# A change to a kernel

A Trainium2 kernel in Tile for eight cores. Each change is traced through the code before it is run; then its result is given, and at the end why.

## The inputs

From the reference program:

~~~python
D_MODEL = 1024
BATCH = 1
SEQ = 512
DEPTH = 2
N_EVEN = (DEPTH + 1) // 2
N_ODD = DEPTH // 2
MIX_WIDTH = D_MODEL
EPS = 1e-6
HG_DIM = 128
HG_WIDTH = MIX_WIDTH // 2
HG_HEADS = HG_WIDTH // HG_DIM
DA_HEAD_DIM = 64
DA_V_DIM = 2 * DA_HEAD_DIM
DA_WIDTH = MIX_WIDTH - HG_WIDTH
DA_HEADS = DA_WIDTH // DA_V_DIM
DA_QK_WIDTH = DA_HEADS * 2 * DA_HEAD_DIM
Q_BLOCK = 128
GLA_HEADS = 4
GLA_DK = MIX_WIDTH // 2 // GLA_HEADS
GLA_DV = MIX_WIDTH // GLA_HEADS
GLA_GATE_RANK = 16
GLA_TAU = 16.0
CHUNK = 64
N_GROUPS = 4
EXPERTS_PER_GROUP = 4
N_EXPERTS = N_GROUPS * EXPERTS_PER_GROUP
TOP_K = 2
D_EXPERT = D_MODEL // 2
EVEN_SIZES = (HG_WIDTH, HG_WIDTH, HG_WIDTH, HG_WIDTH, DA_QK_WIDTH, DA_QK_WIDTH, DA_WIDTH)
EVEN_IN = 3584
ODD_SIZES = (GLA_HEADS * GLA_DK, GLA_HEADS * GLA_DK, GLA_HEADS * GLA_DV, MIX_WIDTH, GLA_GATE_RANK)
ODD_IN = 3088
kernel_name = 'hybrid_hgrn2_diffattn_gla_hmoe'
~~~

The reference program's inputs, by name, type and shape, before any split over the cores:

~~~text
x: bfloat16 [1, 512, 1024]
attn_norm: bfloat16 [2, 1024]
ffn_norm: bfloat16 [2, 1024]
even_w_in: bfloat16 [1, 1024, 3584]
even_w_out: bfloat16 [1, 1024, 1024]
hg_lb_logits: bfloat16 [1, 512]
hg_o_norm: bfloat16 [1, 128]
da_q_norm: bfloat16 [1, 64]
da_k_norm: bfloat16 [1, 64]
da_lambda: bfloat16 [1, 4, 64]
da_subln: bfloat16 [1, 128]
odd_w_in: bfloat16 [1, 1024, 3088]
gla_w_alpha: bfloat16 [1, 16, 512]
gla_b_alpha: bfloat16 [1, 512]
gla_o_norm: bfloat16 [1, 256]
odd_w_out: bfloat16 [1, 1024, 1024]
moe_w_group: bfloat16 [2, 1024, 4]
moe_b_group: bfloat16 [2, 4]
moe_w_router: bfloat16 [2, 4, 1024, 4]
moe_b_router: bfloat16 [2, 4, 4]
moe_w_gate: bfloat16 [2, 16, 1024, 512]
moe_w_up: bfloat16 [2, 16, 1024, 512]
moe_w_down: bfloat16 [2, 16, 512, 1024]
~~~

## The kernel

This version passes the check below. Parts that the changes do not touch are left out, as marked.

~~~python
import numpy as np
import concourse.bass as bass
from concourse import mybir
import ml_dtypes
F32 = mybir.dt.float32
BF = mybir.dt.bfloat16
I32 = mybir.dt.int32
AF = mybir.ActivationFunctionType
OP = mybir.AluOpType
AX = mybir.AxisListType
# ... lines 11 to 16 stand in the diff
    every = ("core_a", "core_b", "hbm")
    return {
        "moe_w_gate": (None, every, None, None),
        "moe_w_up": (None, every, None, None),
        "moe_w_down": (None, every, None, None),
    }
def _constants():
    i = np.arange(128)
    ident = np.eye(128, dtype=np.float32)
    ones = np.ones((128, 128), np.float32)
# ... lines 27 to 32 stand in the diff
    scan[:, [0, 128]] = 0.0
# ... lines 34 to 41 stand in the diff
        self.tc, self.nc, self.ins, self.out = tc, tc.nc, ins, outs[0]
    def dbg(self, name, ap):
        if DBG is not None:
            DBG(name, ap)
    def ps(self, dtype=F32, cols=512):
        return self.psum.tile([128, cols], dtype, tag="ps", name="ps")
    def act(self, out, in_, func, **kw):
        return self.nc.scalar.activation(out, in_, func, **kw)
    def rsqrt(self, out, in_, scale):
        self.act(out, in_, AF.Ln, bias=self.eps[:], scale=scale)
# ... lines 52 to 59 left out
    def after(self, inst, dep, sync=True):
        kind = mybir.DependencyClass.Sync if sync else mybir.DependencyClass.NoSync
        self.tc.add_manual_dep(inst.ins, dep.ins.name, mybir.DependencyInfo(kind, mybir.DependencyReason.DATA), reason="order")
    def warm(self, n):
# ... lines 64 to 66 left out
        ps = self.ps()
        for _ in range(n):
            t = nc.tensor.matmul(ps[:], lhsT=self.ident_b, rhs=self.cbf[:, 0:512], start=True, stop=True)
            self.tc.add_manual_dep(t.ins, last.name, info, reason="order")
            last = t.ins
    def setup(self):
        nc, ins = self.nc, self.ins
        nc.scalar.preload_act_table_set("natural_log_exp_and_others")
        cst, cbf, masks = _constants()
        cst_d = nc.inline_tensor(cst, name="cst_f32")
        cbf_d = nc.inline_tensor(cbf, name="cst_bf")
        msk_d = nc.inline_tensor(masks, name="cst_msk")
        P, mix = self.persist, self.mix
        self.eps = P.tile([128, 1], F32, name="eps")
        nc.vector.memset(self.eps[:], EPS)
        self.cst = P.tile([128, cst.shape[1]], F32, name="cst")
        self.cbf = P.tile([128, cbf.shape[1]], BF, name="cbf")
# ... lines 84 to 90 stand in the diff
        self.xtok = mix.tile([128, 4, 1024], BF, tag="xtok", name="xtok")
        x = ins["x"][0]
        da(out=self.cbf[:], in_=cbf_d[:, :])
        for a in range(4):
            d(out=self.xtok[:, a, :], in_=x[128 * a : 128 * a + 128, :])
        self.cols = P.tile([128, 8], BF, name="cols")
        self.wn = P.tile([128, 8], F32, name="wn")
        da(out=self.cols[:], in_=ins["attn_norm"][0].rearrange("(k p) -> p k", p=128))
        nc.gpsimd.tensor_copy(self.wn[:], self.cols[:])
        self.win0 = mix.tile([128, 8, 576], BF, tag="win0", name="win0")
        self.load_win(0, self.win0)
        d(out=self.cst[:], in_=cst_d[:, :])
        self.qk_b = P.tile([128, 1], BF, name="qk_b")
        d(out=self.qk_b[0:64, :], in_=ins["da_q_norm"][0].unsqueeze(1))
        d(out=self.qk_b[64:128, :], in_=ins["da_k_norm"][0].unsqueeze(1))
# ... lines 106 to 116 left out
        for h in range(2):
            for a in range(4):
                d(out=self.xo[64 * h + 16 * a : 64 * h + 16 * a + 16, :], in_=xs[bass.ds(pid, 1), a, :, 512 * h : 512 * h + 512].rearrange("o t d -> (o t) d"))
# ... lines 120 to 122 left out
        for l in range(2):
# ... lines 124 to 127 left out
            self.wf.append(rows(f"wf{l}", (w[0:512], w[512:1024]), 512))
# ... lines 129 to 135 left out
            self.wrb.append(wb)
            self.brb.append(bb)
# ... lines 138 to 147 left out
    def prepare(self):
# ... lines 149 to 163 left out
        self.xa = P.tile([128, 512], F32, name="xa")
# ... lines 165 to 204 left out
        self.wg, self.wu, self.wd = [], [], []
# ... lines 206 to 214 left out
    def input_norm(self):
        nc, mx = self.nc, self.mix
        xT = self.persist.tile([128, 2, 8, 512], BF, tag="H", name="xT")
        ss, rr = mx.tile([128, 4], F32, name="ss0"), mx.tile([128, 4], F32, name="rr0")
        def square(a):
            junk = mx.tile([128, 1024], BF, tag="junk", name="junk")
# ... lines 221 to 240 left out
    def spread(self, rr):
        nc, mx = self.nc, self.mix
# ... lines 243 to 247 left out
        self.rr = rr
# ... lines 249 to 253 left out
        for n, (k, hl) in enumerate(self.order):
# ... lines 255 to 258 left out
        ps = self.ps()
        for i, (k, hl) in enumerate(self.order):
# ... lines 261 to 263 left out
        for i, (k, hl) in enumerate(self.order):
            self.nc.tensor.matmul(out, lhsT=self.wcols(hl, k, off, m), rhs=self.tok(hl, k, 0, 4), start=(i == 0), stop=(i == 15))
    def gla(self, q, k, lf, v, dv, emit):
        nc, mx = self.nc, self.mix
        def t(name, shape=(128, 256), bufs=1):
            return mx.tile(list(shape), F32, tag=name, name=name, bufs=bufs)
# ... lines 270 to 309 left out
        def fill(n, zk, zq):
# ... lines 311 to 315 left out
            for hf in range(2):
                nc.vector.copy_predicated(dst[:, 2 * hf : 2 * hf + 2, :], self.msk[:, n : n + 1, :].to_broadcast([128, 2, 128]), pz[hf][:, 0:256].rearrange("p (b i) -> p b i", b=2))
        def blocks():
            pa, pb, pc = self.ps(), self.ps(), self.ps()
            up = qe[64:128, 0:128], qx[64:128, 0:128]
            jobs = [(0, 1, ke[0:64, 0:128], qe[0:64, 128:256], pa[:, 0:128]), (2, 3, ke[64:128, 0:128], qe[64:128, 128:256], pc[:, 0:128])]
            jobs += [(j, 2 + i, kx[64:128, 128 * j : 128 * j + 128], up[i], pb[:, 256 * j + 128 * i : 256 * j + 128 * i + 128]) for j in range(2) for i in range(2)]
            for n, (j, i, lhsT, rhs, o) in enumerate(jobs):
                nc.tensor.matmul(o, lhsT=lhsT, rhs=rhs, start=True, stop=True)
                blk[j, i] = off[:, n, :]
            self.act(off[:, 0, :], pa[:, 0:128], AF.Copy)
            self.act(off[:, 1, :], pc[:, 0:128], AF.Copy)
            self.act(off[:, 2:6, :].rearrange("p b i -> p (b i)"), pb[:], AF.Copy)
# ... lines 329 to 348 left out
    def mixer0(self):
        nc, mx = self.nc, self.mix
        us = self.us = mx.tile([128, 4, 2, 192], F32, tag="us", name="us")
        pqk, pf, pq = self.ps(), self.ps(), self.ps()
        self.full(128, 128, pqk[:])
        self.packed(64, pf)
        self.spread(self.rr1)
        self.packed(0, pq)
        def t(name, cols=256, tag=None):
            return mx.tile([128, cols], F32, tag=tag or name, name=name)
        self.qkw = mx.tile([128, 1], F32, name="qkw")
        nc.gpsimd.tensor_scalar(self.qkw[0:64, :], self.qk_b[0:64, :], 0.125, None, OP.mult)
        nc.gpsimd.tensor_copy(self.qkw[64:128, :], self.qk_b[64:128, :])
        qk, sq, rs, qn, kn = t("qk", 512), t("sq", 512), t("rs", 512), mx.tile([64, 512], F32, name="qn"), mx.tile([64, 512], F32, name="kn")
        nc.vector.tensor_tensor(qk[:], pqk[:], self.rbc[:], OP.mult)
        self.act(sq[:], qk[:], AF.Square)
        pss = self.ps()
        nc.tensor.matmul(pss[:], lhsT=self.bd, rhs=sq[:], start=True, stop=True)
        self.rsqrt(rs[:], pss[:], 1.0)
        nc.vector.scalar_tensor_tensor(kn[:], qk[64:128, :], self.qkw[64:128, :], rs[64:128, :], OP.mult, OP.mult)
        nc.vector.scalar_tensor_tensor(qn[:], qk[0:64, :], self.qkw[0:64, :], rs[0:64, :], OP.mult, OP.mult)
        ff, af, u, L, t1, k, g2, lf = (t(n) for n in ("ff", "af", "u", "L", "t1", "k", "g2", "lf"))
        nc.vector.tensor_tensor(ff[:], pf[:, 0:256], self.rbp[:], OP.mult)
        self.act(af[:], ff[:], AF.Abs)
        self.act(u[:], af[:], AF.Exp, scale=-1.0)
        self.act(L[:], u[:], AF.Ln, bias=1.0)
        nc.gpsimd.tensor_scalar(g2[:], ff[:], 0.0, -20.0, OP.min, OP.max)
        nc.vector.tensor_tensor(lf[:], g2[:], L[:], OP.subtract)
        nc.vector.scalar_tensor_tensor(t1[:], ff[:], 0.0, L[:], OP.max, OP.add)
# ... lines 378 to 382 left out
        P = mx.tile([128, 4, 512], F32, tag="xtok", name="P")
        PT = mx.tile([128, 4, 512], F32, name="PT")
        mx_, rsum, rinv = mx.tile([128, 4], F32, name="mx_"), mx.tile([128, 4], F32, name="rsum"), mx.tile([128, 4], F32, name="rinv")
        v, gr, ge = mx.tile([128, 4, 256], F32, name="v"), mx.tile([128, 4, 64], F32, name="gr"), mx.tile([128, 4, 64], F32, name="ge")
        def scores(i):
            n = 128 * (i + 1)
            ps = self.ps()
            nc.tensor.matmul(ps[:, 0:n], lhsT=qn[:, 128 * i : n], rhs=kn[:, 0:n], start=True, stop=False)
            nc.tensor.matmul(ps[:, 128 * i : n], lhsT=self.ident_b, rhs=self.neg_b, start=False, stop=True)
            nc.vector.tensor_reduce(mx_[:, i : i + 1], ps[:, 0:n], AX.X, OP.max, negate=True)
            self.act(P[:, i, 0:n], ps[:, 0:n], AF.Exp, bias=mx_[:, i : i + 1], accum_out=rsum[:, i : i + 1])
            nc.vector.reciprocal(rinv[:, i : i + 1], rsum[:, i : i + 1])
        def values(i):
            n = 128 * (i + 1)
            pt = self.ps()
            for j in range(i + 1):
                nc.tensor.transpose(pt[:, 128 * j : 128 * j + 128], P[:, i, 128 * j : 128 * j + 128], self.ident)
            if i % 2:
                nc.vector.tensor_copy(PT[:, i, 0:n], pt[:, 0:n])
            else:
                self.act(PT[:, i, 0:n], pt[:, 0:n], AF.Copy)
        def output(i):
            po = self.ps()
            for j in range(i + 1):
                nc.tensor.matmul(po[:, 0:128], lhsT=PT[:, i, 128 * j : 128 * j + 128], rhs=v[:, j, 128:256], start=(j == 0), stop=(j == i))
            self.act(us[:, i, 1, 0:128], po[:, 0:128], AF.Copy, scale=rinv[:, i : i + 1])
        def rows(a):
            ps = self.rows_proj(a, 256, 320)
            nc.vector.tensor_scalar(v[:, a, :], ps[:, 0:256], self.rr[:, a : a + 1], None, OP.mult)
            self.act(gr[:, a, :], ps[:, 256:320], AF.Copy, scale=self.rr[:, a : a + 1])
        def emit(i, ps):
            self.act(us[:, i, 0, 0:128], ps[:, 0:128], AF.Copy)
# ... lines 415 to 436 left out
    def mixer1(self):
        nc, mx = self.nc, self.mix
        us = self.us = mx.tile([128, 4, 2, 192], F32, tag="us", name="us")
        def t(name, cols=256):
            return mx.tile([128, cols], F32, name=name)
# ... lines 442 to 487 left out
    def owner(self, l):
        nc, mx, tc = self.nc, self.mix, self.tc
# ... lines 490 to 492 left out
        with tc.collective(replica_groups=GROUPS, shared_outs=[U], sems=2) as cc:
            n1 = 128 if l == 0 else 192
            jobs = [(1, 0, 4, n1), (0, 0, 2, 192), (0, 2, 4, 192)] if l == 0 else [(1, 0, 2, 192), (0, 0, 2, 192), (1, 2, 4, 192), (0, 2, 4, 192)]
            for c, a0, a1, n in jobs:
                cc.remote_dma_broadcast_einops(U[64 * c + 16 * a0 : 64 * c + 16 * a1, :, 0:n], self.us[:, a0:a1, c, 0:n], remote_sem=cc.sems[0],
                                               rearrange="R (S t) a f -> S (a t) R f", sizes={"a": a1 - a0, "t": 16})
            cc.wait_inc(cc.sems[0], 16 * len(jobs), acquire=[U])
        def t(name, cols=512):
            return mx.tile([128, cols], F32, tag="o_" + name, name=name)
        V = U.rearrange("p (h two) f -> p h two f", two=2)
        c, junk, cn, ss = big[:, 1536:2048], tmp[:, 0:512], tmp[:, 512:1024], t("ss", 4)
# ... lines 504 to 536 left out
        po = self.ps()
# ... lines 538 to 547 left out
    def rms_factor(self):
        nc, W = self.nc, self.work
        junk = W.tile([128, 512], F32, tag="rj", name="rj")
        ss = W.tile([128, 1], F32, tag="rss", name="rss")
        nc.vector.scalar_tensor_tensor(junk[:], self.xa[:], 1.0, self.xa[:], OP.mult, OP.mult, accum_out=ss[:])
        ps = self.ps()
        nc.tensor.matmul(ps[:, 0:1], lhsT=self.pair, rhs=ss[:], start=True, stop=True)
        rs = W.tile([128, 1], F32, tag="rs1", name="rs1")
        self.rsqrt(rs[:], ps[:, 0:1], 1.0 / 1024.0)
        return rs
    def transposed(self, h):
        nc = self.nc
        ps = self.ps()
        for c in range(4):
            nc.tensor.transpose(ps[:, 128 * c : 128 * c + 128], h[:, 128 * c : 128 * c + 128], self.ident)
        return ps
    def route(self, l, rs, hr):
        nc, W = self.nc, self.work
        def s(name, n, p=64, dt=F32):
            return W.tile([p, n], dt, tag=name, name=name)
        pl = self.ps()
        for i in range(8):
            dh, c = divmod(i, 4)
            nc.tensor.matmul(pl[0:64, 0:20], lhsT=hr[:, c, 64 * dh : 64 * dh + 64], rhs=self.wr[l][:, i, :], start=(i == 0), stop=(i == 7))
        lg = s("lg", 20)
        nc.vector.scalar_tensor_tensor(lg[:], pl[0:64, 0:20], rs[0:64, :], self.br[l][:], OP.mult, OP.add)
        gl, la = lg[:, 0:4], lg[:, 4:20].rearrange("p (g e) -> p g e", g=4)
        ng, eg, sg, pen, el, m8, d, ex, sel, den, comb = (s(n, z) for n, z in (
            ("ng", 1), ("eg", 4), ("sg", 1), ("pen", 4), ("el", 16), ("m8", 8), ("d", 16), ("ex", 16), ("sel", 16), ("den", 1), ("comb", 16)))
        nc.vector.tensor_reduce(ng[:], gl, AX.X, OP.max, negate=True)
        self.act(eg[:], gl, AF.Exp, bias=ng[:], accum_out=sg[:])
        nc.vector.tensor_scalar(pen[:], gl, ng[:], 0.0, OP.add, OP.is_lt)
        nc.vector.scalar_tensor_tensor(el[:].rearrange("p (g e) -> p g e", g=4), pen[:].unsqueeze(2).to_broadcast([64, 4, 4]), -1e30, la, OP.mult, OP.add)
        nc.vector.max(m8[:], el[:])
        nc.vector.tensor_scalar(d[:], el[:], m8[:, 0:1], None, OP.subtract)
# ... lines 583 to 586 left out
        nc.vector.tensor_scalar(comb[:], sel[:], den[:], sg[:], OP.mult, OP.mult)
        return comb
    def one_hot(self, S, pos):
        for a in range(4):
            for e in range(2):
                self.nc.vector.tensor_scalar(S[:, a, e, :], self.iota_b[:, 0:CAP], pos[:, a, e : e + 1], None, OP.is_equal)
    def gather(self, xg, S, H, n):
        nc, C = self.nc, CAP
        for kk in range(4):
            ps = self.ps()
            for i in range(2):
                dh, c = divmod(2 * kk + i, 4)
                for a in range(4):
                    nc.tensor.matmul(ps[:, 2 * C * i : 2 * C * i + 2 * C], lhsT=H[:, n, a, dh, 128 * c : 128 * c + 128],
                                     rhs=S[:, a].rearrange("p e c -> p (e c)"), start=(a == 0), stop=(a == 3))
            i_ = ps[:, 0 : 4 * C].rearrange("p (k e c) -> p k e c", k=2, e=2)
            if kk % 2:
                t = nc.vector.tensor_copy(xg[:, 2 * kk : 2 * kk + 2, :, n, :], i_)
# ... lines 605 to 622 stand in the diff
        for fp in range(2):
            pg, pu = self.ps(), self.ps()
            for f in range(2):
                fs = slice(256 * fp + 128 * f, 256 * fp + 128 * f + 128)
                for w, p in ((self.wg[e], pg), (self.wu[e], pu)):
                    for k in range(8):
                        nc.tensor.matmul(p[:, nh * C * f : nh * C * f + nh * C], lhsT=w[:, k, fs],
                                         rhs=xg[:, k, e].rearrange("p n c -> p (n c)"), start=(k == 0), stop=(k == 7))
            g3, u3 = (p[:, 0 : 2 * nh * C].rearrange("p (f n c) -> p f n c", f=2, n=nh) for p in (pg, pu))
            def b(name):
                return Z.tile([128, 2, C], F32, tag=name, name=name, bufs=2)
            sl, ac = b("sl"), b("ac")
            fo = slice(2 * fp, 2 * fp + 2)
            if nh == 2:
                gl, gs, ul = b("gl"), b("gs"), b("ul")
                self.act(gl[:], g3[:, :, 1, :], AF.Copy)
                nc.vector.tensor_tensor(gs[:], g3[:, :, 0, :], gl[:], OP.add)
                self.act(ul[:], u3[:, :, 1, :], AF.Copy)
                nc.vector.tensor_tensor(ul[:], u3[:, :, 0, :], ul[:], OP.add)
                sil = self.act(sl[:], gs[:], AF.Silu)
                nc.vector.tensor_tensor(ac[:], sl[:], ul[:], OP.mult)
                self.act(ab[:, 0, fo, :], ac[:], AF.Copy)
                nc.vector.tensor_tensor(ab[:, 1, fo, :], ac[:], ab[:, 0, fo, :], OP.subtract)
            else:
                sil = self.act(sl[:], g3[:, :, 0, :], AF.Silu)
                nc.vector.tensor_tensor(ab[:, 0, fo, :], sl[:], u3[:, :, 0, :], OP.mult)
            if table is not None:
                self.after(sil, table, False)
        if between is not None:
            between()
        for dh in range(2):
            py = self.ps()
            for f in range(4):
                for n in range(nh):
                    nc.tensor.matmul(py[0:C, :], lhsT=ab[:, n, f, :], rhs=self.wd[e][:, f, 512 * dh : 512 * dh + 512],
                                     start=(f == 0 and n == 0), stop=(f == 3 and n == nh - 1))
            s = slice(512 * dh, 512 * dh + 512)
            self.act(y[:, e, 0, s], py[0:C, :], AF.Copy, scale=ws[:, e : e + 1])
# ... lines 661 to 681 stand in the diff
        S, xg = S[:, :, 0], xg[:, :, 0]
        pe, cwe, ST, ws = t("pe", [128, 4, 1]), t("cwe", [128, 4, 2], BF), t("ST", [C, 4, 128], BF), t("ws", [C, 1])
        wd, wgu, Hk, y = t("wd", [128, 4, 512], BF), t("wgu", [128, 2, 8, 128], BF), t("Hk", [128, nh, 4, 128], BF), t("y", [C, nh, 1024], BF)
# ... lines 685 to 694 stand in the diff
                with tc.For_i(0, 8, 1) as k:
                    ps = self.ps()
                    for n in terms:
                        nc.vector.tensor_copy(Hk[:, n], H[:, n].rearrange("p a h f -> p a (h f)")[:, :, bass.ds(k * 128, 128)])
                        for a in range(4):
                            nc.tensor.matmul(ps[:, C * n : C * n + C], lhsT=Hk[:, n, a, :], rhs=S[:, a, :], start=(a == 0), stop=(a == 3))
                    nc.vector.tensor_copy(xg[:, bass.ds(k, 1)], ps[:, 0 : C * nh].rearrange("p (o n c) -> p o n c", o=1, n=nh))
                ps, pw = self.ps(BF, 1024), self.ps()
                for a in range(4):
                    nc.tensor.transpose(ps[0:C, 128 * a : 128 * a + 128], S[:, a, :], self.ident_b)
                    nc.tensor.matmul(pw[0:C, 0:2], lhsT=S[:, a, :], rhs=cwe[:, a, :], start=(a == 0), stop=(a == 3))
                nc.vector.tensor_copy(ST[:].rearrange("p a t -> p (a t)"), ps[0:C, 0:512])
                nc.vector.tensor_reduce(ws[:], pw[0:C, 0:2], AX.X, OP.add)
                with tc.For_i(0, 4, 1) as f:
                    pg, pu = self.ps(), self.ps()
                    for i, (key, p, r) in enumerate((("moe_w_gate", pg, gs), ("moe_w_up", pu, ul))):
                        nc.sync.dma_start(out=wgu[:, i], in_=ins[key][l, bass.ds(e, 1), :, bass.ds(f * 128, 128)].rearrange("o (k p) f -> p (o k) f", p=128))
                        for k in range(8):
                            nc.tensor.matmul(p[:, 0 : nh * C], lhsT=wgu[:, i, k, :], rhs=xg[:, k].rearrange("p n c -> p (n c)"), start=(k == 0), stop=(k == 7))
                        nc.vector.tensor_copy(r[:], p[:, 0:C])
                        if nh == 2:
                            nc.vector.tensor_tensor(r[:], p[:, C : 2 * C], r[:], OP.add)
                    self.act(sl[:], gs[:], AF.Silu)
                    nc.vector.tensor_tensor(ul[:], sl[:], ul[:], OP.mult)
                    hi = ab[:, 0, bass.ds(f, 1), :].rearrange("p o c -> p (o c)")
                    nc.vector.tensor_copy(hi, ul[:])
                    if nh == 2:
                        nc.vector.tensor_tensor(ab[:, 1, bass.ds(f, 1), :].rearrange("p o c -> p (o c)"), ul[:], hi, OP.subtract)
                for dh in range(2):
                    py, s = self.ps(), slice(512 * dh, 512 * dh + 512)
                    nc.sync.dma_start(out=wd[:], in_=ins["moe_w_down"][l, bass.ds(e, 1), :, s].rearrange("o (k p) d -> p (o k) d", p=128))
                    for f in range(4):
                        for n in terms:
                            nc.tensor.matmul(py[0:C, :], lhsT=ab[:, n, f, :], rhs=wd[:, f, :], start=(f == 0 and n == 0), stop=(f == 3 and n == nh - 1))
                    nc.vector.tensor_scalar(y[:, 0, s], py[0:C, :], ws[:], None, OP.mult)
                    if nh == 2:
                        nc.vector.scalar_tensor_tensor(y[:, 1, s], py[0:C, :], ws[:], y[:, 0, s], OP.mult, OP.subtract)
                with tc.For_i(0, 4, 1) as a:
                    for p, (c0, m) in enumerate(PIECES):
                        for dh in range(2):
                            ps, c = self.ps(), 512 * dh + c0
                            for n in terms:
# ... lines 737 to 747 stand in the diff
        xw = W.tile([128, 512], F32, tag="xw", name="xw")
        nc.gpsimd.tensor_tensor(xw[:], self.xa[:], self.wf[l][:], OP.mult)
        rs = self.rms_factor()
        hs = W.tile([128, nh, 512], BF, tag="hs", name="hs")
        self.act(hs[:, 0, :], xw[:], AF.Copy, scale=rs[:])
        if nh == 2:
            h = W.tile([128, 512], F32, tag="rh", name="rh")
            nc.gpsimd.tensor_scalar(h[:], xw[:], rs[:], None, OP.mult)
            nc.gpsimd.tensor_tensor(hs[:, 1, :], h[:], hs[:, 0, :], OP.subtract)
# ... lines 757 to 766 stand in the diff
            send(0, 0)
            cc.remote_dma_broadcast_einops(cw[:], comb[:], remote_sem=cc.sems[0], rearrange="R (a t) (S e) -> S (R t) a e", sizes={"a": 4, "t": 16})
            send(0, 1)
# ... lines 770 to 779 stand in the diff
        nc.vector.tensor_scalar(maskb[:], cw[:], 0.0, None, OP.is_gt)
        pp = self.ps()
        p3 = pp[:, 0:8].rearrange("p (a e) -> p a e", a=4)
        for a in range(4):
            for b in range(a + 1):
                nc.tensor.matmul(p3[:, a, :], lhsT=self.tri_b if a == b else self.ones_b, rhs=maskb[:, b, :], start=(b == 0), stop=(b == a))
        pos = W.tile([128, 4, 2], F32, tag="pos", name="pos")
        nc.vector.scalar_tensor_tensor(pos[:], p3, 1.0, maskb[:], OP.add, OP.mult)
        S = Z.tile([128, 4, 2, C], BF, name="S")
# ... lines 789 to 820 stand in the diff
                at += 16 * n
            self.HT = HT
            rr = self.rr1 = W.tile([128, 4], F32, tag="rr1", name="rr1")
        else:
            o = W.tile([128, 512], BF, name="o_fin")
            O = Z.tile([128, 4, 2, 512], BF, name="O_fin")
        hts = [W.tile([128, 2, 2, n // 128, 64], BF, name=f"hts{c0}") for c0, n in PIECES] if l == 0 else None
# ... lines 828 to 847 stand in the diff
            m = n // 128
            for c in range(m):
                nc.tensor.transpose(ps[:, 128 * c : 128 * c + 128], hw[:, 128 * c : 128 * c + 128], self.ident)
# ... lines 851 to 864 stand in the diff
                        cc.remote_dma_broadcast_einops(HT[p][:, hl].rearrange("p r k t -> p r (k t)"), hts[p][:, hl].rearrange("p h c t -> p (h c t)"),
                                                       remote_sem=cc.sems[2 + 2 * p + hl], repeat="R p f -> S p R f")
                else:
                    for dh in range(2):
                        cc.remote_dma_broadcast_einops(O[:, :, dh, c0 : c0 + n], o[64 * dh : 64 * dh + 64, c0 : c0 + n], remote_sem=cc.sems[2 + p],
                                                       repeat="R (a t) f -> S (R t) a f", sizes={"a": 4, "t": 16})
            if l == 0:
                rs = self.rms_factor()
                cc.remote_dma_broadcast_einops(rr[:].unsqueeze(2), rs[0:64, :], remote_sem=cc.sems[6], repeat="R (a t) f -> S (R t) a f", sizes={"a": 4, "t": 16})
                for p in range(2):
                    for hl in range(2):
                        cc.wait_inc(cc.sems[2 + 2 * p + hl], 16, acquire=[HT[p][:, hl]])
                cc.wait_inc(cc.sems[6], 16, acquire=[rr[:]])
# ... lines 878 to 884 stand in the diff
                    (nc.sync if dh else nc.scalar).dma_start(out=self.out[0].rearrange("(a p) (h f) -> p a h f", a=4, h=2)[:, :, dh, c0 : c0 + n], in_=O[:, :, dh, c0 : c0 + n])
    def next_layer_input(self):
        nc, HT = self.nc, self.HT
        HB = self.mix.tile([128, 2, 8, 512], BF, name="HB")
        where, self.order = {}, []
        for p, (c0, n) in enumerate(PIECES):
            m = n // 128
            for hl in range(2):
                for dh in range(2):
                    for c in range(m):
                        k = 4 * dh + c0 // 128 + c
                        where[k] = (p, m * dh + c)
                        self.order.append((k, hl))
        src = lambda hl, k: HT[where[k][0]][:, hl, :, where[k][1], :].rearrange("p r (a t) -> p a r t", a=4)
        for n, (k, hl) in enumerate(self.order):
            eng = nc.gpsimd if n % 4 == 3 else nc.vector
            last = eng.tensor_copy(HB[:, hl, k, :].rearrange("p (a r t) -> p a r t", a=4, r=8), src(hl, k))
        self.load_wout(1, last)
        self.load_moe(1, last)
        self.tok = lambda hl, k, a0, a1: src(hl, k)[:, a0:a1]
        self.stat = lambda hl, k, a: HB[:, hl, k, 128 * a : 128 * a + 128]
        self.wcols = lambda hl, k, off, n: self.win1[:, k, off : off + n]
    def run(self):
        tc = self.tc
        with tc.sbuf_pool(name="persist", bufs=1) as self.persist, tc.sbuf_pool(name="wp", bufs=1) as self.wp, \
             tc.sbuf_pool(name="work", bufs=1) as self.work, tc.psum_pool(name="psum", bufs=8) as self.psum:
            with tc.sbuf_pool(name="mix0", bufs=1) as self.mix:
# ... lines 912 to 915 left out
                self.owner(0)
            with tc.sbuf_pool(name="yp0", bufs=1) as self.yp:
                self.moe(0)
            with tc.sbuf_pool(name="mix1", bufs=1) as self.mix:
                self.next_layer_input()
                self.mixer1()
                self.owner(1)
# ... lines 923 to 926 left out
~~~

## The check

Each version is built for the chip and then run in the instruction-level simulator with its race detector on. The run must end, and the outputs must be finite and agree with the reference within bounds. A version can fail by a data race, a semaphore race, a deadlock, NaN or inf, wrong values, a read of memory that it has not written, or a refusal by the build. The simulator fills memory that was never written with NaN and refuses most reads of bytes that still belong to an earlier tile. Tile gives a tile its slot at its first write; tiles of one tag take their slots in the order in which the code first writes them, while other ready work may be reordered; a deadlock over slots is found when the kernel is built. The race detector takes semaphore waits and drains, with what follows from them, as order. Queue order serves between TensorE's matmuls and transposes, except in the row-tile case below; on another engine it does not order a compute instruction's write after an earlier compute instruction's read, whatever the distance. It also counts as data races, when nothing orders them, two engines on one PSUM bank and 32-partition quadrant, reads included; two matmuls from different row tiles of one tiling mode into one bank and quadrant; and two Pool instructions in which different Q7 cores both read or both write the same 16 partitions, the cores being counted from each operand's start partition. A wait on an engine's compute instruction covers its earlier compute instructions. Most reads of SBUF or PSUM bytes last written under another tensor's name are refused, padding included.

## Change 1, to the kernel above

~~~diff
--- before.py
+++ after.py
@@ -11,6 +11,7 @@
 GROUPS = [list(range(8))]
 EPS = 1e-6
 CAP = 96
+ROWS = 32
 PIECES = ((0, 256), (256, 256))
 DBG = None
 def input_shard_spec():
@@ -27,6 +28,7 @@
     pair = (i[:, None] % 64 == i[None, :] % 64).astype(np.float32)
     bd = (i[:, None] // 64 == i[None, :] // 64).astype(np.float32) / 64.0
     tri = (i[:, None] < i[None, :]).astype(np.float32)
+    same16 = (i[:, None] // 16 == i[None, :] // 16).astype(np.float32)
     iota1 = np.broadcast_to(np.arange(1, 129, dtype=np.float32), (128, 128))
     neg = np.where(i[None, :] <= i[:, None], 0.0, -1e30).astype(np.float32)
     scan = np.ones((128, 256), np.float32)
@@ -34,8 +36,9 @@
     j, q = i[:, None], i[None, :]
     masks = [(j // (2 * h) == q // (2 * h)) & (j % (2 * h) < h) & (q % (2 * h) >= h) for h in (64, 32, 16, 8)]
     masks.append((j // 8 == q // 8) & (j <= q))
-    f32 = np.concatenate([ident, ones, pair, bd, scan], 1)
-    b16 = np.concatenate([ident, ones, tri, neg, iota1], 1).astype(ml_dtypes.bfloat16)
+    owner = 16.0 * (i[:, None] // 16).astype(np.float32)
+    f32 = np.concatenate([ident, ones, pair, bd, scan, owner, owner - 16.0], 1)
+    b16 = np.concatenate([ident, ones, tri, neg, iota1, same16, same16 * tri], 1).astype(ml_dtypes.bfloat16)
     return f32, b16, np.concatenate(masks, 1).astype(np.int32)
 class Kern:
     def __init__(self, tc, ins, outs):
@@ -84,7 +87,8 @@
         self.msk = P.tile([128, 5, 128], I32, name="msk")
         self.ident, self.ones, self.pair, self.bd = (self.cst[:, 128 * i : 128 * i + 128] for i in range(4))
         self.scanm = self.cst[:, 512:768]
-        self.ident_b, self.ones_b, self.tri_b, self.neg_b, self.iota_b = (self.cbf[:, 128 * i : 128 * i + 128] for i in range(5))
+        self.owner16 = [self.cst[:, 768 + b : 769 + b] for b in range(2)]
+        self.ident_b, self.ones_b, self.tri_b, self.neg_b, self.iota_b, self.same_b, self.tris_b = (self.cbf[:, 128 * i : 128 * i + 128] for i in range(7))
         pid = self.pid = nc.sync.partition_id()
         self.head = pid // 2
         d, da = nc.sync.dma_start, nc.scalar.dma_start
@@ -605,18 +609,70 @@
             else:
                 t = self.act(xg[:, 2 * kk : 2 * kk + 2, :, n, :], i_, AF.Copy)
         return t
-    def slots(self, ST, ws, S, cwh):
+    def sender_rows(self, T, maskb):
+        nc, W, g = self.nc, self.work, self.nc.gpsimd
+        used = W.tile([128, 4], BF, tag="used", name="used")
+        g.tensor_tensor(used[:], maskb[:, :, 0], maskb[:, :, 1], OP.max)
+        pr = self.ps()
+        for a in range(4):
+            for b in range(a + 1):
+                nc.tensor.matmul(pr[:, a : a + 1], lhsT=self.tris_b if a == b else self.same_b, rhs=used[:, b : b + 1], start=(b == 0), stop=(b == a))
+        rk, gt, key = W.tile([128, 4], F32, tag="rk", name="rk"), W.tile([128, 3, 4], F32, tag="rgt", name="rgt"), W.tile([128, 2, 4], F32, tag="rkey", name="rkey")
+        nc.vector.scalar_tensor_tensor(rk[:], pr[:, 0:4], 1.0, used[:], OP.add, OP.mult)
+        for b in range(3):
+            g.tensor_scalar(gt[:, b, :], rk[:], 16.0 * b, None, OP.is_gt)
+        g.tensor_tensor(gt[:, 0:2, :], gt[:, 0:2, :], gt[:, 1:3, :], OP.subtract)
+        for b in range(2):
+            g.tensor_scalar(key[:, b, :], rk[:], self.owner16[b], None, OP.add)
+        g.tensor_tensor(key[:], key[:], gt[:, 0:2, :], OP.mult)
+        for b in range(2):
+            g.tensor_tensor(T[:, :, b, :], self.iota_b.unsqueeze(1).to_broadcast([128, 4, 128]), key[:, b, :].unsqueeze(2).to_broadcast([128, 4, 128]), OP.is_equal)
+    def owner_rows(self, RT, comb):
+        nc, W, g = self.nc, self.work, self.nc.gpsimd
+        c3 = comb[:].rearrange("p (r e) -> p r e", e=2)
+        mo, cs = W.tile([64, 8], BF, tag="mo", name="mo"), W.tile([64, 8], F32, tag="mos", name="mos")
+        g.tensor_tensor(cs[:], c3[:, :, 0], c3[:, :, 1], OP.max)
+        g.tensor_scalar(mo[:], cs[:], 0.0, None, OP.is_gt)
+        po = self.ps()
+        nc.tensor.matmul(po[0:64, 0:8], lhsT=self.tri_b[0:64, 0:64], rhs=mo[:], start=True, stop=True)
+        ro = W.tile([64, 8], F32, tag="ro", name="ro")
+        nc.vector.scalar_tensor_tensor(ro[:], po[0:64, 0:8], 1.0, mo[:], OP.add, OP.mult)
+        for b in range(2):
+            g.tensor_tensor(RT[:, b].rearrange("t (r j) -> t r j", j=16), self.iota_b[0:64, 16 * b : 16 * b + 16].unsqueeze(1).to_broadcast([64, 8, 16]),
+                            ro[:].unsqueeze(2).to_broadcast([64, 8, 16]), OP.is_equal)
+    def excess(self, cwa):
+        nc, W, g = self.nc, self.work, self.nc.gpsimd
+        mk, m2 = W.tile([128, 4, 16], BF, tag="mk", name="mk"), W.tile([128, 4, 8], BF, tag="m2", name="m2")
+        g.tensor_scalar(mk[:], cwa[:], 0.0, None, OP.is_gt)
+        mv = mk[:].rearrange("p a (r e) -> p a r e", e=2)
+        g.tensor_tensor(m2[:], mv[:, :, :, 0], mv[:, :, :, 1], OP.max)
+        pf = self.ps()
+        for a in range(4):
+            nc.tensor.matmul(pf[:, 0:16], lhsT=self.ones_b, rhs=mk[:, a, :], start=(a == 0), stop=(a == 3))
+        for a in range(4):
+            nc.tensor.matmul(pf[:, 16:24], lhsT=self.same_b, rhs=m2[:, a, :], start=(a == 0), stop=(a == 3))
+        ov = W.tile([128, 24], BF, tag="ov", name="ov")
+        nc.vector.tensor_scalar(ov[:, 0:16], pf[:, 0:16], float(CAP), None, OP.is_gt)
+        nc.vector.tensor_scalar(ov[:, 16:24], pf[:, 16:24], float(ROWS), None, OP.is_gt)
+        nc.tensor.matmul(pf[:, 32:56], lhsT=self.ones_b, rhs=ov[:], start=True, stop=True)
+        tot, gate, n = W.tile([128, 1], F32, tag="tot", name="tot"), W.tile([128, 1], F32, tag="gate", name="gate"), W.tile([1, 1], I32, tag="cnti", name="cnti")
+        nc.vector.tensor_reduce(tot[:], pf[:, 32:56], AX.X, OP.add)
+        nc.vector.tensor_scalar(gate[:], tot[:], 0.0, None, OP.is_equal)
+        nc.vector.tensor_copy(n[:], tot[0:1, :])
+        return nc.values_load(n[0:1, 0:1], min_val=0, max_val=128 * 24), gate
+    def slots(self, ST, ws, S, T, cwh, gate):
         nc, C = self.nc, CAP
         pw = self.ps()
         for e in range(2):
-            ps = self.ps(BF, 1024)
+            ps = self.ps()
             for a in range(4):
-                nc.tensor.transpose(ps[0:C, 128 * a : 128 * a + 128], S[:, a, e, :], self.ident_b)
-            nc.vector.tensor_copy(ST[:, e].rearrange("p a t -> p (a t)"), ps[0:C, 0:512])
+                nc.tensor.matmul(ps[0:C, 0:256], lhsT=S[:, a, e, :], rhs=T[:, a].rearrange("p b r -> p (b r)"), start=(a == 0), stop=(a == 3))
+            self.act(ST[:, e].rearrange("p b r -> p (b r)"), ps[0:C, 0:256], AF.Copy)
         for e in range(2):
             for a in range(4):
                 nc.tensor.matmul(pw[0:C, 2 * e : 2 * e + 2], lhsT=S[:, a, e, :], rhs=cwh[:, a, e, :], start=(a == 0), stop=(a == 3))
         nc.vector.tensor_reduce(ws[:], pw[0:C, 0:4].rearrange("p (e n) -> p e n", e=2), AX.X, OP.add)
+        nc.vector.tensor_scalar(ws[:], ws[:], gate[0:C, :], None, OP.mult)
     def expert(self, e, y, xg, ws, nh, table, between=None):
         nc, Z, C = self.nc, self.yp, CAP
         ab = Z.tile([128, nh, 4, C], BF, tag="ab", name="ab", bufs=2)
@@ -661,21 +717,24 @@
             if nh == 2:
                 nc.vector.scalar_tensor_tensor(y[:, e, 1, s], py[0:C, :], ws[:, e : e + 1], y[:, e, 0, s], OP.mult, OP.subtract)
         return sil
-    def scatter(self, Y, y, ST, nh, p, dh, done=None):
+    def scatter(self, Y, y, ST, nh, p):
         nc = self.nc
-        c0, n = PIECES[p]
-        for a in range(4):
+        c0, m = PIECES[p]
+        for b in range(2):
             ps = self.ps()
-            i = 0
-            for e in range(2):
-                for hl in range(nh):
-                    nc.tensor.matmul(ps[:, 0:n], lhsT=ST[:, e, a, :], rhs=y[:, e, hl, 512 * dh + c0 : 512 * dh + c0 + n],
-                                     start=(i == 0), stop=(i == 2 * nh - 1))
-                    i += 1
-            t = nc.vector.tensor_tensor(Y[p][:, a, dh, :], ps[:, 0:n], Y[p][:, a, dh, :], OP.add)
-            if done is not None:
-                done.append(t)
-    def overflow(self, l, Y, pos, H, cwh, nh, S, xg):
+            for dh in range(2):
+                jobs = [(e, n) for e in range(2) for n in range(nh)]
+                for i, (e, n) in enumerate(jobs):
+                    c = 512 * dh + c0
+                    nc.tensor.matmul(ps[:, m * dh : m * dh + m], lhsT=ST[:, e, b, :], rhs=y[:, e, n, c : c + m], start=(i == 0), stop=(i == len(jobs) - 1))
+            f = lambda n: Y[p][:, b, n].rearrange("p h f -> p (h f)")
+            if nh == 2 or b == 0:
+                self.act(f(0), ps[:, 0 : 2 * m], AF.Copy)
+            else:
+                nc.vector.tensor_copy(f(0), ps[:, 0 : 2 * m])
+            if nh == 2:
+                nc.vector.tensor_tensor(f(1), ps[:, 0 : 2 * m], f(0), OP.subtract)
+    def overflow(self, l, pos, H, cwh, nh, S, xg):
         nc, tc, Z, C, ins = self.nc, self.tc, self.yp, CAP, self.ins
         def t(name, shape, dtype=F32):
             return Z.tile(shape, dtype, tag=f"v_{name}", name=f"v_{name}")
@@ -685,10 +744,13 @@
         ab = Z.tile([128, nh, 4, C], BF, tag="ab", name="v_ab", bufs=2)
         gs, ul, sl = t("gs", [128, C]), t("ul", [128, C]), t("sl", [128, C])
         terms = range(nh)
+        Y, YR = ([self.wp.tile([128, 4, 2, 256] if w == "Y" else [128, 8, 256], F32, tag=f"{w_}{i}", name=f"v_{w}{i}") for w_ in tags] for w, i, tags in (("Y", 0, ("wg", "wu")), ("R", 1, ("wg", "wu"))))
+        for p in range(2):
+            nc.gpsimd.memset(Y[p][:], 0.0)
         with tc.For_i(0, 2, 1) as e:
-            nc.vector.tensor_copy(pe[:], pos[:, :, bass.ds(e, 1)])
+            nc.vector.tensor_scalar(pe[:], pos[:, :, bass.ds(e, 1)], float(C), None, OP.add)
             nc.vector.tensor_copy(cwe[:].unsqueeze(2), cwh[:, :, bass.ds(e, 1), :])
-            with tc.For_i(0, (512 - 1) // C, 1):
+            with tc.For_i(0, (512 + C - 1) // C, 1):
                 nc.vector.tensor_scalar(pe[:], pe[:], -float(C), None, OP.add)
                 for a in range(4):
                     nc.vector.tensor_scalar(S[:, a, :], self.iota_b[:, 0:C], pe[:, a, :], None, OP.is_equal)
@@ -737,11 +799,19 @@
                                 nc.tensor.matmul(ps[:, 0:m], lhsT=ST[:, bass.ds(a, 1), :].rearrange("p o t -> p (o t)"), rhs=y[:, n, c : c + m], start=(n == 0), stop=(n == nh - 1))
                             u = Y[p][:, bass.ds(a, 1), dh, :].rearrange("p o f -> p (o f)")
                             nc.vector.tensor_tensor(u, ps[:, 0:m], u, OP.add)
+        with tc.collective(replica_groups=GROUPS, shared_outs=[YR[0][:], YR[1][:]], sems=2) as cc:
+            for p in range(2):
+                for dh in range(2):
+                    cc.remote_dma_broadcast_einops(YR[p][64 * dh : 64 * dh + 64], Y[p][:, :, dh, :], remote_sem=cc.sems[p], rearrange="R (S t) a f -> S (a t) R f", sizes={"a": 4, "t": 16})
+            for p in range(2):
+                cc.wait_inc(cc.sems[p], 32, acquire=[YR[p][:]])
+        for p, (c0, m) in enumerate(PIECES):
+            for r in range(8):
+                nc.vector.tensor_tensor(self.xa[:, c0 : c0 + m], self.xa[:, c0 : c0 + m], YR[p][:, r, :], OP.add)
     def moe(self, l):
         nc, tc, W, Z = self.nc, self.tc, self.work, self.yp
         nh = 2 if l == 0 else 1
         C = CAP
-        dt = F32 if l == 0 else BF
         ph = self.transposed(self.xa)
         hr = W.tile([128, 4, 128], F32, tag="hr", name="hr")
         self.act(hr[:].rearrange("p c t -> p (c t)"), ph[:], AF.Copy)
@@ -757,10 +827,10 @@
         comb = self.route(l, rs, hr)
         Hf = self.persist.tile([128, 8192], BF, tag="H", name="H")
         H = Hf[:, 0 : 4096 * nh].rearrange("p (n a h f) -> p n a h f", n=nh, a=4, h=2)
-        Y = [Z.tile([128, 4, 2, n], dt, name=f"Y{c0}") for c0, n in PIECES]
-        YR = [Z.tile([128, 8, n], dt, name=f"YR{c0}") for c0, n in PIECES]
+        Y, YR = ([Z.tile([128, 2, nh, 2, n], BF, name=f"{w}{c0}") for c0, n in PIECES] for w in ("Y", "YR"))
+        cwa = W.tile([128, 4, 16], F32, tag="cwa", name="cwa")
         cw = W.tile([128, 4, 2], F32, tag="cw", name="cw")
-        with tc.collective(replica_groups=GROUPS, shared_outs=[cw[:], Hf[:]], sems=5) as cc:
+        with tc.collective(replica_groups=GROUPS, shared_outs=[cw[:], Hf[:], cwa[:]], sems=6) as cc:
             def send(n, dh):
                 cc.remote_dma_broadcast_einops(H[:, n, :, dh, :], hs[64 * dh : 64 * dh + 64, n, :], remote_sem=cc.sems[1 + 2 * n + dh],
                                                repeat="R (a t) f -> S (R t) a f", sizes={"a": 4, "t": 16})
@@ -770,10 +840,12 @@
             if nh == 2:
                 send(1, 0)
                 send(1, 1)
+            cc.remote_dma_broadcast_einops(cwa[:], comb[:], remote_sem=cc.sems[5], repeat="R (a t) e -> S (R t) a e", sizes={"a": 4, "t": 16})
             cc.wait_inc(cc.sems[0], 16, acquire=[cw[:]])
             for n in range(nh):
                 for dh in range(2):
                     cc.wait_inc(cc.sems[1 + 2 * n + dh], 16, acquire=[H[:, n, :, dh, :]])
+            cc.wait_inc(cc.sems[5], 16, acquire=[cwa[:]])
         table = nc.scalar.preload_act_table_set("silu_and_others")
         self.after(table, self.last_exp, False)
         maskb = W.tile([128, 4, 2], BF, tag="maskb", name="maskb")
@@ -789,32 +861,37 @@
         self.one_hot(S, pos)
         cwh = W.tile([128, 4, 2, 2], BF, tag="cwh", name="cwh")
         nc.gpsimd.tensor_copy(cwh[:, :, :, 0], cw[:])
-        t = nc.gpsimd.tensor_tensor(cwh[:, :, :, 1], cw[:], cwh[:, :, :, 0], OP.subtract)
-        for p in range(2):
-            self.after(nc.gpsimd.memset(Y[p][:], 0.0), t, False)
+        nc.gpsimd.tensor_tensor(cwh[:, :, :, 1], cw[:], cwh[:, :, :, 0], OP.subtract)
         xg = Z.tile([128, 8, 2, nh, C], BF, name="xg")
         for n in range(nh):
             self.gather(xg, S, H, n)
-        ST = Z.tile([C, 2, 4, 128], BF, name="ST")
+        T, RT, RH = Z.tile([128, 4, 2, 128], BF, name="T"), Z.tile([64, 2, 128], BF, name="RT"), Z.tile([128, 2, 64], BF, name="RH")
+        self.sender_rows(T, maskb)
+        self.owner_rows(RT, comb)
+        ST = Z.tile([C, 2, 2, 128], BF, name="ST")
         ws = W.tile([C, 2], F32, tag="ws", name="ws")
-        pc = self.ps()
-        cnt, cnti = W.tile([1, 1], F32, tag="cnt", name="cnt"), W.tile([1, 1], I32, tag="cnti", name="cnti")
         def between():
-            self.slots(ST, ws, S, cwh)
-            for a in range(4):
-                nc.tensor.matmul(pc[0:1, 0:2], lhsT=self.ones_b[:, 0:1], rhs=maskb[:, a, :], start=(a == 0), stop=(a == 3))
-            nc.vector.tensor_reduce(cnt[:], pc[0:1, 0:2], AX.X, OP.max)
-            nc.vector.tensor_copy(cnti[:], cnt[:])
-            self.count = nc.values_load(cnti[0:1, 0:1], min_val=0, max_val=512)
+            self.count, gate = self.excess(cwa)
+            self.slots(ST, ws, S, T, cwh, gate)
+            ps = self.ps(BF, 1024)
+            for b in range(2):
+                nc.tensor.transpose(ps[:, 64 * b : 64 * b + 64], RT[:, b, :], self.ident_b[0:64, 0:64])
+            self.act(RH[:].rearrange("p b t -> p (b t)"), ps[:, 0:128], AF.Copy)
         y = Z.tile([C, 2, nh, 1024], BF, name="y")
         self.expert(0, y, xg, ws, nh, table, between)
-        sil = self.expert(1, y, xg, ws, nh, table)
-        with tc.If(self.count > C):
-            self.overflow(l, Y, pos, H, cwh, nh, S, xg)
+        self.expert(1, y, xg, ws, nh, table)
+        with tc.collective(replica_groups=GROUPS, shared_outs=[YR[0][:], YR[1][:]], sems=2) as cc:
+            for p in range(2):
+                self.scatter(Y, y, ST, nh, p)
+                cc.remote_dma_broadcast_einops(YR[p][:].rearrange("p b n h f -> p (b n h f)"), Y[p][:].rearrange("p b n h f -> p (b n h f)"), remote_sem=cc.sems[p],
+                                               rearrange="R (S j) f -> S (R j) f", sizes={"j": 16})
+            for p in range(2):
+                cc.wait_inc(cc.sems[p], 16, acquire=[YR[p][:]])
+        with tc.If(self.count > 0):
+            self.overflow(l, pos, H, cwh, nh, S, xg)
         table = nc.scalar.preload_act_table_set("natural_log_exp_and_others")
-        first = []
         if l == 0:
-            flat = self.persist.tile([128, 8192], BF, tag="H", name="HT")
+            flat = self.persist.tile([128, 8192], BF, tag="HT", name="HT")
             HT, at = [], 0
             for c0, n in PIECES:
                 HT.append(flat[:, at : at + 16 * n].rearrange("p (n r k t) -> p n r k t", n=2, r=8, t=64))
@@ -828,20 +905,15 @@
         def total(p, c0, n):
             s = slice(c0, c0 + n)
             x, R = self.xa[:, s], YR[p]
+            ps = self.ps()
+            jobs = [(b, hl) for b in range(2) for hl in range(nh)]
+            for i, (b, hl) in enumerate(jobs):
+                for dh in range(2):
+                    nc.tensor.matmul(ps[64 * dh : 64 * dh + 64, 0:n], lhsT=RH[:, b, :], rhs=R[:, b, hl, dh, :], start=(i == 0), stop=(i == len(jobs) - 1))
             if l == 1:
-                ps = self.ps()
-                for r in range(8):
-                    nc.tensor.matmul(ps[:, 0:n], lhsT=self.ident_b, rhs=R[:, r, :], start=(r == 0), stop=(r == 7))
                 nc.vector.tensor_tensor(o[:, s], ps[:, 0:n], x, OP.add)
                 return
-            q0, q1, r0 = (Z.tile([128, m, n], F32, tag=f"sum{i}{c0}", name=f"sum{i}") for i, m in enumerate((2, 1, 1)))
-            nc.gpsimd.tensor_tensor(r0[:], R[:, 5:6], R[:, 6:7], OP.add)
-            nc.vector.tensor_tensor(q0[:], R[:, 0:2], R[:, 2:4], OP.add)
-            nc.vector.tensor_tensor(q1[:], q0[:, 0:1], q0[:, 1:2], OP.add)
-            nc.gpsimd.tensor_tensor(r0[:], r0[:], R[:, 7:8], OP.add)
-            nc.vector.tensor_tensor(x, x, R[:, 4, :], OP.add)
-            nc.vector.tensor_tensor(x, x, q1[:, 0], OP.add)
-            nc.vector.tensor_tensor(x, x, r0[:, 0], OP.add)
+            nc.vector.tensor_tensor(x, ps[:, 0:n], x, OP.add)
             hw = Z.tile([128, n], F32, tag=f"hw{c0}", name="hw")
             nc.vector.tensor_tensor(hw[:], x, self.wa1[:, s], OP.mult)
             ps = self.ps()
@@ -851,14 +923,8 @@
             p4 = ps[:, 0:n].rearrange("p (c h t) -> p h c t", c=m, h=2)
             self.act(hts[p][:, 0], p4, AF.Copy)
             nc.vector.tensor_tensor(hts[p][:, 1], p4, hts[p][:, 0], OP.subtract)
-        after = [flat[:], rr[:]] if l == 0 else [O[:]]
-        with tc.collective(replica_groups=GROUPS, shared_outs=[YR[0][:], YR[1][:]] + after, sems=7) as cc:
-            for p in range(2):
-                for dh in range(2):
-                    self.scatter(Y, y, ST, nh, p, dh, first)
-                    cc.remote_dma_broadcast_einops(YR[p][64 * dh : 64 * dh + 64], Y[p][:, :, dh, :], remote_sem=cc.sems[p], rearrange="R (S t) a f -> S (a t) R f", sizes={"a": 4, "t": 16})
+        with tc.collective(replica_groups=GROUPS, shared_outs=[flat[:], rr[:]] if l == 0 else [O[:]], sems=7) as cc:
             for p, (c0, n) in enumerate(PIECES):
-                cc.wait_inc(cc.sems[p], 32, acquire=[YR[p][:]])
                 total(p, c0, n)
                 if l == 0:
                     for hl in range(2):
@@ -878,7 +944,6 @@
             else:
                 for p, (c0, n) in enumerate(PIECES):
                     cc.wait_inc(cc.sems[2 + p], 32, acquire=[O[:, :, :, c0 : c0 + n]])
-        self.after(table, first[0])
         if l == 1:
             for c0, n in PIECES:
                 for dh in range(2):
~~~

### Trace

1. Hunks in order.
 - `ROWS = 32`.
 - Constants: `same16`, `same16 * tri`, `owner`, `owner - 16.0` are appended to the f32 and bf16 tables.
 - Views `owner16`, `same_b`, `tris_b`.
 - New `sender_rows`, `owner_rows`, `excess`; `slots` builds `ST` as [C,2,2,128] by matmul and scales `ws` by `gate`.
 - `scatter` writes compact rows `Y[p]` in bf16 terms.
 - `overflow` gets F32 `Y`, `YR` in `wp` tags, one more trip and its own collective.
 - `moe`: `cwa` with sems[5], a new exchange before the `If`, `HT` under its own tag, `total` by matmul, the `after(table, first[0])` edge removed.

2. Constant widths. `i[:, None] // 16` is [128,1], so `owner` is one column. f32 columns: 4*128 + 256 = 768, then 768 and 769. `self.cst[:, 768 + b : 769 + b]` takes `owner` and `owner - 16`. The tile is sized by `cst.shape[1]` = 770 and loaded by `d(out=self.cst[:], in_=cst_d[:, :])`. The bf16 table has seven 128-wide blocks for seven names. All values written there are 0, 1 or at most 128 (and the old -1e30), exact where it matters.

3. `sender_rows`. `used` is the pairwise maximum of `maskb`, bf16, SBUF to SBUF on Pool. For column a the matmuls run b = 0..a, `start` at b = 0, `stop` at b = a. Can the next group's start harm column a? It clears written-bits of the bank, not data, and column a is already finished. `rk` is read from PSUM by Vector, which is legal; Pool only sees SBUF.
 Keys: core r, rank 1: gt0 - gt1 = 1, key = 16r + 1, equal to iota column 16r. Rank 16: column 16r + 15. Rank 17: gt1 - gt2 = 1, key = 16r - 16 + 17 = 16r + 1 in block b = 1. Rank 33: both zero. Unused: key 0, never in iota 1..128.

4. In-place overlap: `g.tensor_tensor(gt[:, 0:2, :], gt[:, 0:2, :], gt[:, 1:3, :], OP.subtract)`. Does writing block 1 spoil the second operand of block 0? Block 0 reads blocks 0 and 1 before block 1's output is produced in ascending order. Block 1 then reads blocks 1 and 2. The warning about overlapping halves concerns Vector's 2-port modes, not Pool, so the order holds. All Pool operands here start at partition 0, so each Q7 core keeps its own 16 partitions.

5. `owner_rows` must number the same tokens the same way. Owner row of a token is 16a + t, from `"R (a t) (S e) -> S (R t) a e"`. `tri_b[0:64, 0:64]` counts earlier rows, a first and t second. The sender counts whole earlier a with `same_b` and earlier t with `tris_b`. The ranks agree. `RT[t, b, 16r + j]` is 1 for rank 16b + j + 1. Its transpose [64,128] to [128,64] uses a 64x64 bf16 identity and a bf16 PSUM tile, with even runs. `RH` has partition 16r + j.

6. `slots` and `scatter`. For each e the four a-steps accumulate [96,256] in one bank. `ST[:, e, b, :]` is [96,128] against `y` [96,256]. Two `dh` groups fill columns 0..255 and 256..511: 512 fp32, one bank, finished one after another. For nh = 2, `f(0)` is the bf16 value and `f(1)` the remainder, by ACT then Vector on the same tile, and Tile orders them. The lambda uses the present `b`. Every row of `Y[p]` is written, since unused rows come out zero.

7. Exchange. Source row 16S + j goes to core S at row 16R + j by `"R (S j) f -> S (R j) f"`. One broadcast per p, `wait_inc(cc.sems[p], 16, acquire=[YR[p][:]])`: 16 against 16. `RH` expects expert core r at 16r + j, so it matches. The sends read `Y` after its writers under Tile's tracking.

8. `total`. Do the interleaved groups for dh = 0 and dh = 1 in one bank clear each other? They write partitions 0..63 and 64..127, quadrants {0,1} and {2,3}. The Trainium skill's PSUM page says `first_mm` clears only the quadrants written, and that groups in different quadrants of one bank are independent. Both contract over 128 rows, so no two row tiles meet; different column tiles may share a bank. Output rows 64*dh + token match the layout of `xa`. nh = 2 gives 4 matmuls per half, nh = 1 gives 2.

9. `excess`. `cwa` has all 512 tokens and 16 experts on each core, arriving on sems[5] of six, waited at 16. `pf[:, 0:16]` is the count per expert, `pf[:, 16:24]` rows per sender and core. The third matmul into `pf` needs `ov`, so Vector's reads are finished before it. `tot` is therefore identical on all partitions and cores, with maximum 128*24 = 3072, the bound of `values_load`. All cores take the same branch. `gate` is 1 or 0, and `ws` is scaled inside `slots`, which `between()` calls before any `scale=ws`.

10. `overflow`. Trips: (512 + 95) // 96 = 6. `pe` starts at pos + 96; trip 0 gives pos, trip 1 pos - 96, trip 5 pos - 480, covering pos 512. With gate 0 the ordinary part is zero and this covers everything. `Y` is 4*2*256*4 = 8 KiB and `YR` 8*256*4 = 8 KiB, the size of an [8,512] bf16 weight. The `wg`/`wu` tag lines are left out. Experts 0 and 1 have finished with the weights by then, and `load_moe(1, last)` follows later. Semaphores: two sends per p, 16 each, wait 32. The collective sits inside `tc.If`; the uniform branch of step 9 keeps it matched, but the Trainium skill does not say how the builder treats it there.

11. Removed lines. `first` and `done` are gone everywhere printed. Without `after(table, first[0])`, can the exp table load reach a Silu? It is written after the `If`; a hoist is not excluded by a printed edge, but the skill's ScalarE page says the compiler back end puts a load before every activation needing one, so that costs time rather than values. sems[0] and sems[1] of the last collective are simply idle; waits use 2..6.

12. PSUM slots. At most a few `ps` tiles are live in `between()`: `pf`, then `ps`, `ps`, `pw`, then the transpose tile, each with a reader that needs no later tile. No cycle appears among 8 slots.

13. Space. `HT` under its own tag adds 8192*2 = 16 KiB to `persist`, live through the mixers. In `yp0`, `Y` and `YR` shrink by 16 KiB and the sum tiles by 8 KiB, but that does not offset the mixer phases. The total cannot be formed from the printed lines.

14. Weighing. No certain fault was met. The riskiest new access is the interleaved accumulation in `total`, closed by `ps[64 * dh : 64 * dh + 64, 0:n]` lying in separate quadrants. The remaining doubts are the collective under `If` and the 16 KiB of `HT`, either of which would be met at the build. The forecast is a pass.

Verdict before the run: it passes the check (chance of passing: 71 in 100).

### Result

The version was refused by the build.

~~~text
AssertionError: tensor_tensor on nc.gpsimd: max with in0 dt.bfloat16, in1 dt.bfloat16 and out dt.bfloat16 has no Pool-engine datapath: with a floating-point out the Pool engine runs only pow, or add, subtract and mult on floating-point inputs (neuron-cc: NCC_IBIR766 "the Pool engine only supports pow/add/subtract/mult for float TensorTensor", or NCC_IXCG966 / NCC_IXCG083 when in0 is a 32- or 64-bit integer); use nc.vector.tensor_tensor
~~~

## Trying a fix

The message names a Pool `tensor_tensor` with `OP.max`, both inputs and output bfloat16. With a floating-point output, Pool runs only pow, or add, subtract and mult on floating-point inputs. `used` in `sender_rows` fits: bf16 `maskb` columns, max, bf16 tile; `m2` in `excess` has the same form. `moe` calls `sender_rows` first, so `used` is met first. The change set it off by binding `g` to `self.nc.gpsimd` in its new helpers. The same slip stands in `owner_rows`, whose `cs` takes a float32 max, and in the `OP.is_equal` calls that write bf16 `T` and `RT`. A repair can place all five lines on an engine with these operations. Rebinding `g` to `self.nc.vector` covers them in three lines and keeps each helper's small chain on one engine.

~~~diff
--- before.py
+++ after.py
@@ -611,5 +611,5 @@
         return t
     def sender_rows(self, T, maskb):
-        nc, W, g = self.nc, self.work, self.nc.gpsimd
+        nc, W, g = self.nc, self.work, self.nc.vector
         used = W.tile([128, 4], BF, tag="used", name="used")
         g.tensor_tensor(used[:], maskb[:, :, 0], maskb[:, :, 1], OP.max)
@@ -629,5 +629,5 @@
             g.tensor_tensor(T[:, :, b, :], self.iota_b.unsqueeze(1).to_broadcast([128, 4, 128]), key[:, b, :].unsqueeze(2).to_broadcast([128, 4, 128]), OP.is_equal)
     def owner_rows(self, RT, comb):
-        nc, W, g = self.nc, self.work, self.nc.gpsimd
+        nc, W, g = self.nc, self.work, self.nc.vector
         c3 = comb[:].rearrange("p (r e) -> p r e", e=2)
         mo, cs = W.tile([64, 8], BF, tag="mo", name="mo"), W.tile([64, 8], F32, tag="mos", name="mos")
@@ -642,5 +642,5 @@
                             ro[:].unsqueeze(2).to_broadcast([64, 8, 16]), OP.is_equal)
     def excess(self, cwa):
-        nc, W, g = self.nc, self.work, self.nc.gpsimd
+        nc, W, g = self.nc, self.work, self.nc.vector
         mk, m2 = W.tile([128, 4, 16], BF, tag="mk", name="mk"), W.tile([128, 4, 8], BF, tag="m2", name="m2")
         g.tensor_scalar(mk[:], cwa[:], 0.0, None, OP.is_gt)
~~~

Every max and `is_equal` of the three helpers now goes to Vector, as the message asks. Their operands are in SBUF and start at partition 0, so no quadrants differ. The overlapping subtraction on `gt` still reads each element of block 1 before writing it, since `tensor_tensor` has no 2-port mode. No tile or count changes. What the refusal may have hidden remains: 16 KiB more for `HT`, the `wp` tags, and the collective under `If`. These keep the chance moderate. Chance of passing: 57 in 100.

The patched version was refused by the build.

~~~text
ValueError: Not enough space for pool "mix0" with 86.21875 kb per partition, max_allocated=0 in MemoryType.SB. There was 69.1875 kb per partition left
Pool allocated at kernel.py:976
~~~

### A second try, on top of the first

The run shows the first fault gone, since the Pool refusal no longer appears; the space fault it hid now shows. Pool "mix0" wants 86.21875 KiB per partition and 69.1875 are left: 17.03125 KiB, or 17440 bytes, too few. `tag="HT"` gave `flat` its own 8192 bf16 columns in `persist`, 16384 bytes. The rest comes from small growth: 512 bytes of `cbf`, 256 of `cwa`, and the helpers' small tiles in `work`. So a repair must return the shared tag and 1056 bytes more. Under tag "H", `HT` follows `Hf`, whose last readers, in the gather and `overflow`, stand earlier in the code. `hr`, 2048 bytes in `work`, serves only `moe` and `route`; `yp` is open there, after `mix0` has closed. Moving it suffices and keeps every new table.

~~~diff
--- before.py
+++ after.py
@@ -814,5 +814,5 @@
         C = CAP
         ph = self.transposed(self.xa)
-        hr = W.tile([128, 4, 128], F32, tag="hr", name="hr")
+        hr = Z.tile([128, 4, 128], F32, tag="hr", name="hr")
         self.act(hr[:].rearrange("p c t -> p (c t)"), ph[:], AF.Copy)
         xw = W.tile([128, 512], F32, tag="xw", name="xw")
@@ -892,5 +892,5 @@
         table = nc.scalar.preload_act_table_set("natural_log_exp_and_others")
         if l == 0:
-            flat = self.persist.tile([128, 8192], BF, tag="HT", name="HT")
+            flat = self.persist.tile([128, 8192], BF, tag="H", name="HT")
             HT, at = [], 0
             for c0, n in PIECES:
~~~

The two lines return 16384 + 2048 = 18432 bytes against 17440 missing, so "mix0" fits with 992 to spare. In `yp0` the printed `Y` and `YR` fell by 16 KiB and the sum tiles by 8, far more than `hr` and `T` add. Slot order for tag "H" is that of the passing kernel: `Hf`, then `HT`. Still untested are the collective under `If`, the new ranks and the simulator's race detector, so the forecast stays cautious. Chance of passing: 62 in 100.

The patched version passed the check.

The run confirms that the patched version builds and passes; it was not run on a chip. The patch cures both faults, but no run tested the `hr` move alone or shows the branch with `overflow` taken. It gives up the own slot of `HT`, and it moves the helpers' legal Pool work to Vector as well. "a repair must return the shared tag and 1056 bytes more" is too strict: any 17440 bytes out of `persist`, `wp` and `work` would do.

## Why change 1 failed

The rule that decides the first refusal stands in the message: for a `tensor_tensor` with a floating-point output, Pool has pow, and on floating-point inputs add, subtract and mult, but no maximum and no comparison. Before the change, the printed Pool `tensor_tensor` calls used `OP.mult`, `OP.subtract` and `OP.add`, which kept them inside it.

The second refusal follows another rule. Tiles of one tag share that tag's slots, so a new tag in a pool with `bufs=1` adds its whole size, and a pool opened inside others gets what they leave per partition. `persist`, `wp` and `work` stay open around `mix0`, although `flat` and `hr` are needed only in `moe` or after it. The common tag "H" had protected the space: `xT`, `Hf` and `HT` took turns in one 16 KiB slot. Taking turns is also sound for the remote writes, since `flat` is in `shared_outs` and is written after the last use of `Hf`, as in the passing kernel.

On a chip. The build refuses this version, so no program exists and nothing reaches a chip.

The trace in hindsight. Step 3 went wrong. It says "`used` is the pairwise maximum of `maskb`, bf16, SBUF to SBUF on Pool" and checked only the memory, not whether Pool has that operation. Step 4 judged the Pool operands by partitions and overlap alone; step 5 did not look at the engine of `cs` and `RT`. Step 14's "No certain fault was met" is therefore false as well.

The printed passing kernel gives a hint: its Pool `tensor_tensor` calls use `OP.mult`, `OP.subtract` and, in the removed lines of `total`, `OP.add`, while `is_equal` and `is_gt` stand in `tensor_scalar` calls on Vector. A first `OP.max` or `OP.is_equal` in a Pool `tensor_tensor` was a new form to question.

Step 13 saw rightly that the separate `HT` tag adds 16 KiB through the mixers and that the `yp0` savings do not offset it. The second refusal bears this out; the forecast gave the doubt too little weight. Step 14's other doubt, the collective under `If`, did not stop the build of the patched version.

To carry over. When a change puts a two-tensor operation on the Pool engine, check its op against what that engine runs with a floating-point output: pow, add, subtract or mult, so neither a maximum nor a comparison. When it gives a large tile its own tag in a pool that stays open, count the bytes against every pool opened inside it.
